# A change to a kernel

A Trainium2 kernel in Tile. Each change is traced through the code before it is run; then its result is given, and at the end why.

## The inputs

From the reference program:

~~~python
D_MODEL = 1024
BATCH = 1
SEQ = 256
DEPTH = 2
GRID_W = 64
CTX_LEN = 256
D_FF = 2816
N_SUB = 3
N_MOD = 3 * N_SUB
FFN_HALF = 0.5
NORM_EPS = 1e-6
ROPE_THETA = 10000.0
DEEP_ALPHA = (2 * DEPTH) ** 0.25
DEEP_BETA = (8 * DEPTH) ** -0.25
A_HEADS = 8
A_KV = 2
A_HD = 64
WINDOW = 128
BLOCK = 128
B_HEADS = 4
B_DK = 128
B_DV = 128
CONV_K = 5
CHUNK = 64
C_HEADS = 8
C_KV = 2
C_HD = 128
Q_BLOCK = 128
N_EVEN = (DEPTH + 1) // 2
N_ODD = DEPTH // 2
A_Q = A_HEADS * A_HD
A_KVW = A_KV * A_HD
B_QK = B_HEADS * B_DK
B_VW = B_HEADS * B_DV
B_QKV = 2 * B_QK + B_VW
AB_SIZES = (A_Q, A_KVW, A_KVW, B_QKV, B_VW, B_HEADS, B_HEADS, B_HEADS, B_HEADS)
AB_IN = A_Q + 2 * A_KVW + B_QKV + B_VW + 4 * B_HEADS
AB_OUT = A_Q + B_VW
C_IN = C_HEADS * C_HD + 2 * C_KV * C_HD
C_OUT = C_HEADS * C_HD
kernel_name = 'hybrid_dit_window_delta_axial_gqa'
_drawn_inputs = setup_inputs
def setup_inputs(seed: int = 0) -> dict:
    key = jax.random.key(seed)
    ks = jax.random.split(key, 24)
    f32 = jnp.float32
    nrm = lambda k, shape, sc: jax.random.normal(k, shape, f32) * sc
    dt = jnp.exp(jax.random.uniform(ks[13], (N_EVEN, 2, B_HEADS), f32, np.log(1e-3), np.log(1e-1)))
    return {
        'x': nrm(ks[0], (BATCH, SEQ, D_MODEL), 1.0),
        'c': nrm(ks[1], (BATCH, D_MODEL), 1.0),
        'ctx': nrm(ks[2], (BATCH, CTX_LEN, D_MODEL), 1.0),
        'c_ctx': nrm(ks[3], (D_MODEL,), 1.0),
        'ada_w': nrm(ks[4], (DEPTH, D_MODEL, N_MOD * D_MODEL), 0.5 * D_MODEL ** -0.5),
        'ada_b': nrm(ks[5], (DEPTH, N_MOD * D_MODEL), 0.02),
        'ln_g': 1.0 + nrm(ks[6], (DEPTH, N_SUB, D_MODEL), 0.02),
        'ln_b': nrm(ks[7], (DEPTH, N_SUB, D_MODEL), 0.02),
        'ffn_w_gu': nrm(ks[8], (DEPTH, 2, D_MODEL, 2 * D_FF), D_MODEL ** -0.5),
        'ffn_w_down': nrm(ks[9], (DEPTH, 2, D_FF, D_MODEL), DEEP_BETA * D_FF ** -0.5),
        'ab_w_in': nrm(ks[10], (N_EVEN, D_MODEL, AB_IN), D_MODEL ** -0.5),
        'ab_conv_w': nrm(ks[11], (N_EVEN, CONV_K, B_QKV), CONV_K ** -0.5),
        'ab_a_log': jnp.log(jax.random.uniform(ks[12], (N_EVEN, 2, B_HEADS), f32, 1.0, 16.0)),
        'ab_dt_bias': dt + jnp.log(-jnp.expm1(-dt)),
        'ab_gnorm': 1.0 + nrm(ks[14], (N_EVEN, B_DV), 0.02),
        'ab_sink': nrm(ks[15], (N_EVEN, A_HEADS), 0.5),
        'ab_w_out': nrm(ks[16], (N_EVEN, AB_OUT, D_MODEL), DEEP_BETA * AB_OUT ** -0.5),
        'c_w_in': nrm(ks[17], (N_ODD, D_MODEL, C_IN), D_MODEL ** -0.5),
        'c_q_norm': 1.0 + nrm(ks[18], (N_ODD, C_HD), 0.02),
        'c_k_norm': 1.0 + nrm(ks[19], (N_ODD, C_HD), 0.02),
        'c_w_out': nrm(ks[20], (N_ODD, C_OUT, D_MODEL), DEEP_BETA * C_OUT ** -0.5),
    }
def setup_inputs(seed=0):
    import zlib
    import numpy as np
    out = dict(_drawn_inputs(seed))
    spreads = {}
    factors = {'ctx': 5.439,
     'c_ctx': 2.86,
     'ada_b': 7.157,
     'ab_a_log': 7.827,
     'ab_dt_bias': 4.274,
     'ab_gnorm': 29.69,
     'ab_sink': 64.0,
     'c_q_norm': 25.892,
     'c_k_norm': 24.262}
    for name, (base, spread) in spreads.items():
        noise = np.random.default_rng([zlib.crc32(name.encode()), seed]).standard_normal(out[name].shape)
        drawn = base * np.exp(spread * noise) if base else spread * noise
        out[name] = __import__('jax').numpy.asarray(drawn.astype(out[name].dtype))
    for name, factor in factors.items():
        out[name] = (out[name] * factor).astype(out[name].dtype)
    return out
~~~

## The kernel

This version passes the check below. Parts that the changes do not touch are left out, as marked.

~~~python
from contextlib import ExitStack, contextmanager
import numpy as np
import concourse.bass as bass
import concourse.tile as tile
from concourse import mybir
from concourse._compat import with_exitstack
from concourse.masks import make_identity
F32 = mybir.dt.float32
F32R = mybir.dt.float32r
AF = mybir.ActivationFunctionType
ALU = mybir.AluOpType
AX = mybir.AxisListType
PSUM = bass.MemoryType.PSUM
DRAM = bass.MemoryType.DRAM
D = 1024
KD = 8
TOK = 512
LAT = 256
DFF = 2816
NFF = 22
# ... lines 21 to 28 stand in the diff
    def __init__(self, ctx, tc, io):
        self.ctx, self.tc, self.nc, self.io = ctx, tc, tc.nc, io
        pool = lambda name, bufs=1, **kw: ctx.enter_context(tc.tile_pool(name=name, bufs=bufs, **kw))
        self.pool = pool
        self.const = pool("const")
        self.res = pool("res")
        self.dram = pool("dram", space=DRAM)
        self.wr_bufs, self.ws_bufs = WR_BUFS, WS_BUFS
        self.dbg = None
# ... lines 38 to 46 stand in the diff
        return self.ps.tile([128, 512], F32, tag=tag, name=name or tag, bufs=self.ps_bufs[tag])
    def setup(self):
        nc, c, io = self.nc, self.const, self.io
        self.ident = c.tile([128, 128], F32, name="ident")
        make_identity(nc, self.ident)
        self.mhalf = c.tile([128, 16], F32, name="mhalf")
        nc.gpsimd.memset(self.mhalf, -0.5)
        self.phalf = c.tile([128, 16], F32, name="phalf")
        nc.gpsimd.memset(self.phalf, 0.5)
        self.st = c.tile([128, KD, 32], F32, name="st")
        nc.gpsimd.memset(self.st, 0.0)
        self.cols = c.tile([128, 18, KD, 2], F32, name="cols")
        self.lncol = c.tile([128, 2, 6, KD], F32, name="lncol")
        self.r = self.res.tile([128, 4, D], F32, tag="r", name="r")
        self.new_ht()
        self.gsc = self.dram.tile([6, 2, D], F32, name="gsc")
        cc = c.tile([16, 128], F32, name="cc")
        nc.sync.dma_start(out=cc[0:8], in_=io["c"].rearrange("a (k p) -> (a k) p", p=128))
        nc.sync.dma_start(out=cc[8:16], in_=io["c_ctx"].rearrange("(k p) -> k p", p=128))
        nc.scalar.activation(out=cc, in_=cc, func=AF.Silu)
        pt = self.bank("x")
        nc.tensor.transpose(out=pt[:, 0:16], in_=cc, identity=self.ident[:16, :16])
        nc.vector.tensor_copy(
            out=self.st[:, :, 0:2], in_=pt[:, 0:16].rearrange("p (j k) -> p k j", j=2)
        )
        lg = c.tile([96, 128], F32, name="lg")
        nc.scalar.dma_start(out=lg[0:48], in_=io["ln_g"].rearrange("a b (k p) -> (a b k) p", p=128))
        nc.scalar.dma_start(out=lg[48:96], in_=io["ln_b"].rearrange("a b (k p) -> (a b k) p", p=128))
        pt = self.bank("x")
        nc.tensor.transpose(out=pt[:, 0:96], in_=lg, identity=self.ident[:96, :96])
        nc.vector.tensor_copy(out=self.lncol.rearrange("p a b k -> p (a b k)"), in_=pt[:, 0:96])
    def ada_steps(self, u, startup=False):
        nc, io = self.nc, self.io
# ... lines 80 to 82 left out
        def begin():
            br = self.adp.tile([128, 512], F32, tag="br", name="br", bufs=1)
            nc.gpsimd.memset(br, 0.0)
            for g in range(4):
                l, s = ls[g // 2]
                o = s * D + (g % 2) * 512
                nc.gpsimd.dma_start(
                    out=br[32 * g:32 * g + 2, :], in_=io["ada_b"][l, o:o + 512].partition_broadcast(2)
                )
            state["br"] = br
            state["pt"] = self.bank("x", "pada")
        def step(k):
            if k == 0:
                begin()
            if startup and k >= 2 and k < 6:
                wa = self.wts.tile([128, 2048], F32, tag="wr", name="wa", bufs=self.wr_bufs)
            else:
                wa = self.adp.tile([128, 2048], F32, tag="wa", name="wa", bufs=2)
            aw = io["ada_w"]
            if ls[0][0] == ls[1][0]:
                l, s = ls[0]
                nc.sync.dma_start(out=wa, in_=aw[l, k * 128:(k + 1) * 128, s * D:s * D + 2048])
            else:
                for h, (l, s) in enumerate(ls):
                    nc.sync.dma_start(
                        out=wa[:, h * D:(h + 1) * D], in_=aw[l, k * 128:(k + 1) * 128, s * D:(s + 1) * D]
                    )
            for g in range(4):
                nc.tensor.matmul(
                    out=state["pt"][32 * g:32 * g + 32, :],
                    lhsT=self.st[:, k, :],
# ... lines 114 to 118 left out
        def end():
            rows = self.adp.tile([128, 512], F32, tag="rows", name="rows", bufs=1)
            nc.vector.tensor_tensor(out=rows, in0=state["pt"], in1=state["br"], op=ALU.add)
            if any(m % 3 != 2 for m in mats):
                pt2 = self.bank("x", "padat")
# ... lines 124 to 133 left out
            for mi, m in enumerate(mats):
# ... lines 135 to 141 left out
    def load_gate(self, sub, lat_only=False):
        nc = self.nc
        self.gate = self.row.tile([128, 2, D], F32, tag="gate", name="gate", bufs=1)
        for j in range(1 if lat_only else 2):
            nc.gpsimd.dma_start(
                out=self.gate[:, j, :], in_=self.gsc[sub, j, :].partition_broadcast(128)
            )
# ... lines 149 to 155 stand in the diff
        nc = self.nc
        m = 3 * sub
        shift, scale = self.cols[:, m], self.cols[:, m + 1]
        A = self.const.tile([128, KD, 2], F32, tag="mA", name="mA", bufs=2)
        B = self.const.tile([128, KD, 2], F32, tag="mB", name="mB", bufs=2)
        nc.vector.tensor_scalar(out=A, in0=scale, scalar1=1.0, scalar2=None, op0=ALU.add)
        if sub == 0:
            nc.vector.tensor_copy(out=B, in_=shift)
        else:
            g = self.lncol[:, 0, sub - 1].unsqueeze(2).to_broadcast([128, KD, 2])
            b = self.lncol[:, 1, sub - 1].unsqueeze(2).to_broadcast([128, KD, 2])
            nc.vector.tensor_tensor(out=B, in0=A, in1=b, op=ALU.mult)
            nc.vector.tensor_tensor(out=B, in0=B, in1=shift, op=ALU.add)
            nc.vector.tensor_tensor(out=A, in0=A, in1=g, op=ALU.mult)
        self.mA, self.mB = A, B
    def transpose_tb(self, j):
        nc = self.nc
        t0 = j * LAT
        for k2 in range(KD // 2):
            pt = self.bank("dn", "ptr")
            for kk in range(2):
                k = 2 * k2 + kk
                for tb in range(2):
                    nc.tensor.transpose(
                        out=pt[:, kk * 256 + tb * 128:kk * 256 + tb * 128 + 128],
                        in_=self.r[:, 2 * j + tb, k * 128:(k + 1) * 128],
                        identity=self.ident,
                    )
            for kk in range(2):
                k = 2 * k2 + kk
                src = pt[:, kk * 256:(kk + 1) * 256]
                a, b = self.mA[:, k, j:j + 1], self.mB[:, k, j:j + 1]
                hi, lo = self.hi[:, k, t0:t0 + LAT], self.lo[:, k, t0:t0 + LAT]
                h32 = self.row.tile([128, LAT], F32, tag="h32", name="h32", bufs=3)
                if kk == 0:
                    nc.scalar.activation(out=hi, in_=src, func=AF.Identity, scale=a, bias=b)
                    nc.vector.tensor_scalar(out=h32, in0=src, scalar1=a, scalar2=b, op0=ALU.mult, op1=ALU.add)
                    eng = nc.gpsimd
                else:
# ... lines 195 to 201 stand in the diff
        st = self.const.tile([128, 2, 6], F32, tag="bns", name="bns", bufs=4)
        for h in range(2):
            nc.vector.bn_stats(out=st[:, h, :], in_=x[:, h * 512:(h + 1) * 512])
        mv = self.const.tile([128, 4], F32, tag="mv", name="mv", bufs=4)
        nc.vector.bn_aggr(out=mv[:, 0:2], in_=st)
        nc.vector.tensor_scalar(out=mv[:, 2:3], in0=mv[:, 1:2], scalar1=EPS, scalar2=None, op0=ALU.add)
        nc.gpsimd.tensor_tensor(out=mv[:, 3:4], in0=mv[:, 2:3], in1=self.mhalf[:, 0:1], op=ALU.pow)
# ... lines 209 to 218 stand in the diff
        t = self.wts.tile([128, 2048], F32, tag="wr", name="wr", bufs=self.wr_bufs)
        v = t[:, 0:a * b].rearrange("p (a b) -> p a b", a=a)
        (eng or self.nc.sync).dma_start(out=v, in_=src)
        return v
    def split_w(self, raw):
        a, b = raw.shape[1], raw.shape[2]
        nc = self.nc
        hi = self.wts.tile([128, 1024], F32R, tag="wh", name="wh", bufs=self.ws_bufs)
        lo = self.wts.tile([128, 1024], F32R, tag="wl", name="wl", bufs=self.ws_bufs)
        hv = hi[:, 0:a * b].rearrange("p (a b) -> p a b", a=a)
        lv = lo[:, 0:a * b].rearrange("p (a b) -> p a b", a=a)
        nc.scalar.activation(out=hv, in_=raw, func=AF.Copy)
        nc.vector.tensor_tensor(out=lv, in0=raw, in1=hv.bitcast(F32), op=ALU.subtract)
        return hv, lv
# ... lines 233 to 237 left out
    def proj(self, pt, hv, lv, rg, m=128):
        t0, t1 = rg
        for k in range(KD):
            self.mm3(
                pt[0:m, t0:t1], (hv[:, k, 0:m], lv[:, k, 0:m]),
                (self.hi[:, k, t0:t1], self.lo[:, k, t0:t1]), k == 0, k == KD - 1,
            )
    def ffn(self, sub, lat_only=False, fill=()):
        nc, io, tc = self.nc, self.io, self.tc
        l, i = sub // 3, (sub % 3) // 2
        wgu = io["ffn_w_gu"][l, i].rearrange("(k p) f -> p k f", p=128)
        wdn = io["ffn_w_down"][l, i].rearrange("(k p) f -> p k f", p=128)
        NT = LAT if lat_only else TOK
# ... lines 251 to 288 stand in the diff
            for k0 in range(0, nk, 4):
                n = min(4, nk - k0)
                raw = self.load_w(w[:, k0:k0 + n, dh * 512:(dh + 1) * 512])
                for a in range(0, n, 2):
                    b = min(a + 2, n)
# ... lines 294 to 309 stand in the diff
        rv = self.r[:, t, ds]
        tm = self.row.tile([128, 512], F32, tag="tm", name="tm", bufs=2)
        nc.vector.scalar_tensor_tensor(
            out=tm, in0=pt, scalar=mul, in1=self.gate[:, t // 2, ds], op0=ALU.mult, op1=ALU.mult
        )
        if first:
            nc.vector.scalar_tensor_tensor(out=rv, in0=rv, scalar=ALPHA, in1=tm, op0=ALU.mult, op1=ALU.add)
        else:
            nc.vector.tensor_tensor(out=rv, in0=rv, in1=tm, op=ALU.add)
    def load_x(self):
# ... lines 320 to 355 stand in the diff
        nc.vector.tensor_copy(out=self.identR, in_=self.ident)
        self.maskR = c.tile([P, 2, P], F32R, name="maskR")
        self.tri = c.tile([P, 2, P], F32, name="tri")
        tmp = self.tmp("m")[:, 0:P]
        for d in range(2):
            sg = 1 if d == 0 else -1
            nc.gpsimd.memset(tmp, 0.0)
            nc.gpsimd.affine_select(
                out=tmp, in_=tmp, pattern=[[sg, P]], compare_op=ALU.is_ge, fill=-1e30, base=0, channel_multiplier=-sg,
            )
            nc.vector.tensor_copy(out=self.maskR[:, d], in_=tmp)
            nc.gpsimd.memset(self.tri[:, d], 1.0)
            nc.gpsimd.affine_select(
                out=self.tri[:, d], in_=self.tri[:, d],
                pattern=[[sg, P]], compare_op=ALU.is_ge, fill=0.0, base=0, channel_multiplier=-sg,
# ... lines 371 to 374 left out
        V = nc.vector
# ... lines 376 to 378 left out
        cw = self.tmp("m")[0:60, 0:P]
        nc.scalar.dma_start(out=cw, in_=io["ab_conv_w"][0].rearrange("j (k p) -> (j k) p", p=P))
        pt = self.bank("x", "pcw")
        nc.tensor.transpose(out=pt[:, 0:60], in_=cw, identity=self.ident[:60, :60])
        self.cw = c.tile([P, 5, 12], F32, name="cwc")
        nc.vector.tensor_copy(out=self.cw.rearrange("p j k -> p (j k)"), in_=pt[:, 0:60])
        self.hd = c.tile([P, 2, 8], F32, name="hd")
        nc.gpsimd.dma_start(out=self.hd[:, 0], in_=io["ab_a_log"][0].rearrange("d h -> (d h)").partition_broadcast(P))
        nc.gpsimd.dma_start(out=self.hd[:, 1], in_=io["ab_dt_bias"][0].rearrange("d h -> (d h)").partition_broadcast(P))
        self.gn = c.tile([P, 1], F32, name="gn")
        nc.gpsimd.dma_start(out=self.gn, in_=io["ab_gnorm"][0].rearrange("(p o) -> p o", o=1))
        self.sink = c.tile([P, 8], F32, name="sink")
# ... lines 391 to 397 stand in the diff
        return self.tp.tile([128, 512], F32, tag=tag, name=tag, bufs=self.tp_bufs[tag])
    def sm(self, shape, name):
        return self.abc.tile(shape, F32, name=name)
    def ab_gates(self, w):
        nc, P = self.nc, 128
        sm = self.sm
        raw = self.load_w(w[:, :, 2816:2832])
        hv, lv = self.split_w(raw)
        pt = self.bank("x", "pg")
        self.proj(pt, hv, lv, (0, TOK), m=16)
        gf = self.tmp("m")[0:16, :]
        nc.vector.tensor_copy(out=gf, in_=pt[0:16, :])
        pt = self.bank("x", "pgt")
        for tb in range(4):
# ... lines 412 to 416 left out
        V = nc.vector
        sh = [P, 4, 8]
        y, u, s, q, beta, g = (sm(sh, n) for n in ("gy", "gu", "gs", "gq", "beta", "gg"))
        bc = lambda v: v.unsqueeze(1).to_broadcast(sh)
        nc.scalar.activation(out=beta, in_=gt[:, :, 0:8], func=AF.Exp, scale=-1.0)
        V.tensor_tensor(out=y, in0=gt[:, :, 8:16], in1=bc(self.hd[:, 1]), op=ALU.add)
        V.scalar_tensor_tensor(out=u, in0=y, scalar=-1.0, in1=y, op0=ALU.mult, op1=ALU.min)
# ... lines 424 to 426 left out
        V.tensor_scalar(out=beta, in0=beta, scalar1=1.0, scalar2=None, op0=ALU.add)
        V.reciprocal(out=beta, in_=beta)
        V.tensor_scalar(out=s, in0=u, scalar1=2.0, scalar2=None, op0=ALU.add)
        V.reciprocal(out=s, in_=s)
        V.tensor_tensor(out=s, in0=s, in1=u, op=ALU.mult)
        V.tensor_tensor(out=u, in0=s, in1=s, op=ALU.mult)
        V.tensor_scalar(out=q, in0=u, scalar1=1.0 / 19, scalar2=None, op0=ALU.mult)
        for n in (17, 15, 13, 11, 9, 7, 5, 3):
            V.scalar_tensor_tensor(out=q, in0=q, scalar=1.0 / n, in1=u, op0=ALU.add, op1=ALU.mult)
        V.scalar_tensor_tensor(out=q, in0=q, scalar=1.0, in1=s, op0=ALU.add, op1=ALU.mult)
        V.tensor_scalar(out=y, in0=y, scalar1=0.0, scalar2=None, op0=ALU.max)
        V.scalar_tensor_tensor(out=y, in0=q, scalar=2.0, in1=y, op0=ALU.mult, op1=ALU.add)
        V.scalar_tensor_tensor(out=g, in0=y, scalar=-1.0, in1=bc(ea), op0=ALU.mult, op1=ALU.mult)
        self.beta = beta
        pt = self.bank("x", "pgc")
# ... lines 442 to 455 left out
        V.tensor_tensor(out=self.ekt, in0=gl, in1=gc, op=ALU.subtract)
# ... lines 457 to 459 left out
        V.tensor_scalar(out=self.negegc, in0=self.negegc, scalar1=-1.0, scalar2=None, op0=ALU.mult)
        self.gc = gc
        pt = self.bank("x", "pgr")
        for tb in range(4):
            nc.tensor.transpose(out=pt[0:8, tb * P:(tb + 1) * P], in_=gc[:, tb, :], identity=self.ident)
        self.gr = self.abc.tile([64, 512], F32R, name="gr")
        nc.gpsimd.memset(self.gr.bitcast(F32), 0.0)
        V.tensor_copy(out=self.gr[0:8, :], in_=pt[0:8, :])
        V.tensor_tensor(
            out=self.gr[32:40, :], in0=pt[0:8, :], in1=self.gr[0:8, :].bitcast(F32), op=ALU.subtract
        )
    def ab_conv(self, pt, ch, dst):
        nc = self.nc
        a = self.tmp("cacc")
        w = lambda j: self.cw[:, j, ch:ch + 1]
        nc.scalar.activation(out=a, in_=pt, func=AF.Copy, scale=w(2))
        av = a.rearrange("p (s t) -> p s t", s=2)
        pv = pt.rearrange("p (s t) -> p s t", s=2)
        for j in (0, 1, 3, 4):
            o = j - 2
            t0, t1 = max(0, -o), LAT - max(0, o)
            nc.vector.scalar_tensor_tensor(
                out=av[:, :, t0:t1], in0=pv[:, :, t0 + o:t1 + o], scalar=w(j), in1=av[:, :, t0:t1],
                op0=ALU.mult, op1=ALU.add,
            )
        return nc.scalar.activation(out=dst, in_=a, func=AF.Silu)
    def ab_tok(self, src, name):
        pt = self.bank("x", name)
        for tb in range(4):
# ... lines 489 to 492 left out
    def ab_ssq(self, pt, out):
        nc = self.nc
        sq = self.tmp("sq")
        nc.scalar.activation(out=sq, in_=pt, func=AF.Square)
        nc.vector.tensor_reduce(out=out, in_=sq.rearrange("p (t x) -> p t x", t=4), axis=AX.X, op=ALU.add)
    def ab_pow(self, out, in_, e, scale=None):
        nc = self.nc
        n = int(np.prod(in_.shape[1:]))
        ex = {-0.5: self.mhalf, 0.5: self.phalf}[e]
        nc.gpsimd.tensor_tensor(out=out, in0=in_, in1=ex[:, 0:n].rearrange("p (t h) -> p t h", h=in_.shape[2]), op=ALU.pow)
    def mixer_ab(self):
        nc, io, tc, P = self.nc, self.io, self.tc, 128
        V = nc.vector
        w = io["ab_w_in"][0].rearrange("(k p) f -> p k f", p=P)
        L = self.long
        self.ab_setup()
        self.ab_gates(w)
        skT = L.tile([P, 4, TOK], F32, name="skT")
        sqT = L.tile([P, 2, 4, TOK], F32, name="sqT")
        skt = L.tile([P, 4, 4, P], F32, name="skt")
        vt = L.tile([P, 4, 4, P], F32, name="vt")
        zT = L.tile([P, 4, TOK], F32, name="zT")
# ... lines 515 to 518 left out
        def chunks(c0, fn):
            for p in range(2):
                raw = self.load_w(w[:, :, c0 + 256 * p:c0 + 256 * p + 256])
                for x in range(2):
                    hv, lv = self.split_w(raw[:, :, x * P:(x + 1) * P])
                    pt = self.bank("pm", "pproj")
                    self.proj(pt, hv, lv, (0, TOK))
                    fn(2 * p + x, pt)
        def on_k(h, pt):
            silus.append(self.ab_conv(pt, 4 + h, skT[:, h, :]))
            pk = self.ab_tok(skT[:, h, :], "pkt")
            nc.scalar.activation(out=skt[:, :, h, :], in_=pk.rearrange("p (t x) -> p t x", t=4), func=AF.Copy)
            self.ab_ssq(pk, ssk[:, :, h])
        def on_q(h, pt):
            silus.append(self.ab_conv(pt, h, sqT[:, 0, h, :]))
# ... lines 534 to 545 left out
        V.tensor_scalar(out=ssk, in0=ssk, scalar1=EPS, scalar2=None, op0=ALU.add)
        self.ab_pow(rk, ssk, -0.5)
        self.ab_pow(rki, ssk, 0.5)
        V.tensor_tensor(out=rk, in0=rk, in1=rk, op=ALU.mult)
# ... lines 550 to 554 left out
        V.tensor_tensor(out=aek, in0=a2, in1=self.ekt, op=ALU.mult)
        chunks(768, on_q)
        V.tensor_scalar(out=ssq, in0=ssq, scalar1=EPS, scalar2=None, op0=ALU.add)
        self.ab_pow(rq, ssq, -0.5)
        V.tensor_scalar(out=rq, in0=rq, scalar1=float(P) ** -0.5, scalar2=None, op0=ALU.mult)
# ... lines 560 to 608 left out
        W = self.sp.tile([P, 32, 32], F32, tag="ws", name="W", bufs=2)
        X = self.sp.tile([P, 32, 32], F32, tag="ws", name="X", bufs=2)
# ... lines 611 to 625 left out
    def ab_rest_proj(self):
        nc, io, P = self.nc, self.io, 128
        V = nc.vector
# ... lines 629 to 643 left out
        kk = [self.abc.tile([P, 2, 2, P], F32, name=f"kk{i}") for i in range(1)]
# ... lines 645 to 661 left out
        for p in (2, 0, 1):
            raw = self.load_w(w[:, :, 256 * p:256 * p + 256])
            ws = [self.split_w(raw[:, 4 * x:4 * x + 4, :]) for x in range(2)]
            pts = []
# ... lines 666 to 704 left out
    def attn_a(self):
        nc, P = self.nc, 128
        V = nc.vector
        for tb in (2, 3, 0, 1):
            sl = slice(tb * P, (tb + 1) * P)
            k0 = 0 if tb < 2 else LAT
            nk = TOK - k0
            nb = nk // P
            for c in range(4):
                pO = self.bank("o", "pOa")
                for half in range(2):
# ... lines 716 to 728 left out
                    st = self.abc.tile([P, 8], F32, tag="ast", name="ast", bufs=4)
# ... lines 730 to 760 left out
    def delta_inverse(self):
        nc, P = self.nc, 128
        V = nc.vector
# ... lines 764 to 766 left out
            t = self.wts.tile([P, 4, 4, P], F32, tag="wr", name=f"Xd{d}", bufs=AB_WR)
# ... lines 768 to 775 left out
        for h in range(4):
            for d in range(2):
# ... lines 778 to 792 left out
                N = self.tmp("N")
                nc.scalar.activation(out=N, in_=pN, func=AF.Copy)
                Z = xT
                for it in range(3):
                    pZ = self.bank("n", "pZ")
# ... lines 798 to 802 left out
                    Zn = C if it == 2 else self.tmp("Z").rearrange("p (t x) -> p t x", t=4)
                    V.tensor_tensor(
                        out=Zn, in0=xT, in1=pZ.rearrange("p (t x) -> p t x", t=4), op=ALU.subtract
                    )
                    Z = Zn
    def delta_scan(self):
        nc, P = self.nc, 128
        V = nc.vector
        hs = lambda t, h: t[:, h * P:(h + 1) * P]
        order = ((2, 3, 0, 1), (3, 2, 1, 0))
        S = [None, None]
        Sd = []
        pO, cnt = {}, {}
        zero = self.abc.tile([P, P], F32R, name="zeroR")
        V.tensor_scalar(out=zero, in0=self.ident, scalar1=0.0, scalar2=None, op0=ALU.mult)
        for s in range(4):
            for d in range(2):
                tb = order[d][s]
                sl = slice(tb * P, (tb + 1) * P)
                if tb not in pO:
                    pO[tb] = self.bank("O", f"pO{tb}")
# ... lines 824 to 831 left out
                else:
                    pk = self.bank("ks", "pks")
                    z = self.tmp("z")
                    for h in range(4):
                        nc.tensor.matmul(out=hs(pk, h), lhsT=self.skT[:, h, sl], rhs=hs(S[d], h), start=True, stop=True)
                    for h in range(4):
                        V.scalar_tensor_tensor(
                            out=hs(z, h), in0=hs(pk, h), scalar=self.negegc[:, tb, us[h]:us[h] + 1],
                            in1=self.vt[:, tb, h, :], op0=ALU.mult, op1=ALU.add,
# ... lines 841 to 846 left out
                pY = self.bank("y", "pY")
                va, vs = self.tmp("va"), self.tmp("vs")
                for h in range(4):
                    nc.tensor.matmul(out=hs(pY, h), lhsT=self.AT[:, us[h], tb, :], rhs=hs(z, h), start=True, stop=True)
                for h in range(4):
# ... lines 852 to 856 left out
                    nc.scalar.activation(
                        out=hs(va, h), in_=hs(pY, h), func=AF.Copy, scale=self.a2[:, tb, us[h]:us[h] + 1]
                    )
                if s < 3:
                    pS = self.bank("u", "pSu")
                    for h in range(4):
                        nc.tensor.matmul(out=hs(pS, h), lhsT=self.skt[:, tb, h, :], rhs=hs(vs, h), start=True, stop=True)
                    if s == 0:
                        Sd.append(self.sp.tile([P, 2, TOK], F32, tag="ws", name=f"S{d}", bufs=2))
# ... lines 866 to 868 left out
                    else:
                        for h in range(4):
                            V.scalar_tensor_tensor(
                                out=hs(Sn, h), in0=hs(S[d], h), scalar=self.egl[:, tb, us[h]:us[h] + 1],
                                in1=hs(pS, h), op0=ALU.mult, op1=ALU.add,
# ... lines 874 to 881 left out
                if cnt[tb] == 2:
                    self.delta_out(tb, pO.pop(tb))
    def delta_out(self, tb, pO):
        nc, P = self.nc, 128
        V = nc.vector
        sl = slice(tb * P, (tb + 1) * P)
        p3 = pO.rearrange("p (h x) -> p h x", h=4)
        sq = self.tmp("o")
        nc.scalar.activation(out=sq, in_=pO, func=AF.Square)
        st = self.abc.tile([P, 3, 4], F32, tag="dst", name="dst", bufs=2)
        V.tensor_reduce(out=st[:, 0], in_=sq.rearrange("p (h x) -> p h x", h=4), axis=AX.X, op=ALU.add)
        rq = self.rq[:, tb, :]
        V.tensor_tensor(out=st[:, 1], in0=rq, in1=rq, op=ALU.mult)
        V.tensor_tensor(out=st[:, 0], in0=st[:, 0], in1=st[:, 1], op=ALU.mult)
        V.tensor_scalar(out=st[:, 0], in0=st[:, 0], scalar1=1.0 / P, scalar2=EPS, op0=ALU.mult, op1=ALU.add)
        nc.gpsimd.tensor_tensor(out=st[:, 1], in0=st[:, 0], in1=self.mhalf[:, 0:4], op=ALU.pow)
        V.tensor_tensor(out=st[:, 2], in0=st[:, 1], in1=rq, op=ALU.mult)
        o = self.tmp("o")
        V.tensor_tensor(
            out=o.rearrange("p (h x) -> p h x", h=4), in0=p3, in1=st[:, 2].unsqueeze(2).to_broadcast([P, 4, P]),
            op=ALU.mult,
        )
        pt = self.bank("ks", "pOT")
        for h in range(4):
            nc.tensor.transpose(out=pt[:, h * P:(h + 1) * P], in_=o[:, h * P:(h + 1) * P], identity=self.ident)
        z = self.tmp("o")
# ... lines 908 to 910 left out
        nc.scalar.activation(out=z, in_=z, func=AF.Silu)
        o2 = self.tmp("o")
        V.scalar_tensor_tensor(out=o2, in0=pt, scalar=self.gn, in1=z, op0=ALU.mult, op1=ALU.mult)
        nc.scalar.activation(
            out=self.hi[:, 4:8, sl], in_=o2.rearrange("p (h x) -> p h x", h=4), func=AF.Copy
        )
        V.tensor_tensor(
            out=self.lo[:, 4:8, sl], in0=o2.rearrange("p (h x) -> p h x", h=4),
            in1=self.hi[:, 4:8, sl].bitcast(F32), op=ALU.subtract,
        )
    def ab_phase(self, sub=1):
        tc, nc, io = self.tc, self.nc, self.io
        P = 128
        self.xs = self.dram.tile([P, 4, D], F32, name="xs")
        self.scr_out = self.dram.tile([8, 4, 4, 32, 32], F32, name="scr_out")
        self.scr_in = self.dram.tile([8, 4, 4, 32, 32], F32, name="scr_in")
# ... lines 927 to 934 stand in the diff
            self.new_ht()
            with self.psum(s=3, p=2, o=1, n=2), self.temps(pexp=2, pT=2, xdt=1, N=2, Z=2):
                self.attn_a()
                self.delta_inverse()
# ... lines 939 to 952 stand in the diff
            self.tc.add_manual_dep(
                ins, o.ins.name,
                mybir.DependencyInfo(mybir.DependencyClass.NoSync, mybir.DependencyReason.DATA),
                reason="activation table order",
            )
    def mixer_c(self):
        nc, io, P = self.nc, self.io, 128
        V = nc.vector
        w = io["c_w_in"][0].rearrange("(k p) f -> p k f", p=P)
        L = self.long
        qT = L.tile([P, 8, LAT], F32, name="qT")
        kT = L.tile([P, 2, TOK], F32, name="kT")
        vt = L.tile([P, 4, 2, P], F32, name="vtok")
        gam = L.tile([P, 2, P], F32, name="gam")
        nc.gpsimd.dma_start(out=gam[:, 0], in_=io["c_q_norm"][0].partition_broadcast(P))
        nc.gpsimd.dma_start(out=gam[:, 1], in_=io["c_k_norm"][0].partition_broadcast(P))
        rope = L.tile([P, 2, 2, 64], F32, name="ropec")
        nc.gpsimd.dma_start(out=rope, in_=io["rope_c"].rearrange("(t p) c f -> p t c f", p=P))
        def norm_rot(pt, tb, which):
            p3 = pt[:, 0:256].rearrange("p (h x) -> p h x", h=2)
            st = L.tile([P, 3, 2], F32, tag="cst", name="cst", bufs=4)
            sq = self.tmp("csq")[:, 0:256]
            nc.scalar.activation(out=sq, in_=pt[:, 0:256], func=AF.Square)
            V.tensor_reduce(out=st[:, 0], in_=sq.rearrange("p (h x) -> p h x", h=2), axis=AX.X, op=ALU.add)
            V.tensor_scalar(out=st[:, 1], in0=st[:, 0], scalar1=1.0 / P, scalar2=EPS, op0=ALU.mult, op1=ALU.add)
            nc.gpsimd.tensor_tensor(out=st[:, 2], in0=st[:, 1], in1=self.mhalf[:, 0:2], op=ALU.pow)
            x = self.tmp("cx")
            xn = x[:, 0:256].rearrange("p (h x) -> p h x", h=2)
            V.tensor_tensor(out=xn, in0=p3, in1=st[:, 2].unsqueeze(2).to_broadcast([P, 2, P]), op=ALU.mult)
# ... lines 982 to 987 left out
            t = self.tmp("ct")
            t1, t2, t3, t4 = (t[:, 128 * i:128 * i + 128].rearrange("p (h x) -> p h x", h=2) for i in range(4))
            x1, x2 = xn[:, :, 0:64], xn[:, :, 64:128]
            V.tensor_tensor(out=t1, in0=x1, in1=co, op=ALU.mult)
            V.tensor_tensor(out=t2, in0=x2, in1=si, op=ALU.mult)
            V.tensor_tensor(out=t3, in0=x1, in1=si, op=ALU.mult)
            V.tensor_tensor(out=t4, in0=x2, in1=co, op=ALU.mult)
# ... lines 995 to 1001 stand in the diff
            pts = []
            for tb in range(ntb):
                sl = slice(tb * P, (tb + 1) * P)
                pts.append(self.bank("pm", "pct"))
                for k in range(KD):
                    hv, lv = ws[k // 4]
                    self.mm3(
                        pts[tb][:, 0:256], (self.hi[:, k, sl], self.lo[:, k, sl]),
                        (hv[:, k % 4, :], lv[:, k % 4, :]), k == 0, k == KD - 1,
                    )
                if p == 5:
                    nc.scalar.activation(
                        out=vt[:, tb].rearrange("p h x -> p (h x)"), in_=pts[tb][:, 0:256], func=AF.Copy
                    )
                    continue
                o = norm_rot(pts[tb], tb, 1 if p == 4 else 0)
                pT = self.bank("x", "pcT")
# ... lines 1019 to 1024 left out
        for h in range(8):
            kv = h // 4
            for tb in range(2):
                sl = slice(tb * P, (tb + 1) * P)
                s = self.bank("s", "pSc")
                nc.tensor.matmul(out=s, lhsT=qT[:, h, sl], rhs=kT[:, kv, :], start=True, stop=True)
                st = L.tile([P, 4], F32, tag="cst2", name="cst2", bufs=4)
                V.tensor_reduce(out=st[:, 0:1], in_=s, axis=AX.X, op=ALU.max)
                V.tensor_scalar(out=st[:, 1:2], in0=st[:, 0:1], scalar1=-sc, scalar2=None, op0=ALU.mult)
                pe = self.tmp("cpe")
                nc.scalar.activation(out=pe, in_=s, func=AF.Exp, scale=sc, bias=st[:, 1:2], accum_out=st[:, 2:3])
                V.reciprocal(out=st[:, 3:4], in_=st[:, 2:3])
                V.tensor_scalar(out=pe, in0=pe, scalar1=st[:, 3:4], scalar2=None, op0=ALU.mult)
                pP = self.bank("p", "pcP")
                for b in range(4):
                    nc.tensor.transpose(out=pP[:, b * P:(b + 1) * P], in_=pe[:, b * P:(b + 1) * P], identity=self.ident)
                pT = self.tmp("cpT")
                nc.scalar.activation(out=pT, in_=pP, func=AF.Copy)
                pO = self.bank("o", "pcO")
                for b in range(4):
                    nc.tensor.matmul(
                        out=pO[:, 0:P], lhsT=vt[:, b, kv, :], rhs=pT[:, b * P:(b + 1) * P], start=(b == 0), stop=(b == 3)
                    )
# ... lines 1048 to 1062 stand in the diff
    def pre():
        b.setup()
        b.load_x()
        for f in ada(0, True):
            f()
# ... lines 1068 to 1079 stand in the diff
]
def rope_table(head_dim):
    n = head_dim // 4
    inv = np.float32(10000.0) ** (-np.arange(n, dtype=np.float32) / np.float32(n))
    t = np.arange(LAT)
    ang = np.concatenate(
# ... lines 1086 to 1088 left out
def kernel(**inputs):
    import concourse.bacc as bacc
    from concourse.bass_utils import run_bass_kernel_spmd
    nc = bacc.Bacc("TRN2", target_bir_lowering=False, num_devices=1)
    arrays, io = {}, {}
    data = {name: np.ascontiguousarray(inputs[name]) for name in INS}
    data["rope_a"] = rope_table(64)
    data["rope_c"] = rope_table(128)
    for name, a in data.items():
# ... lines 1098 to 1104 stand in the diff
~~~

## The check

Each version is built for the chip and then run in the instruction-level simulator with its race detector on. The run must end, and the outputs must be finite and agree with the reference within bounds. A version can fail by a data race, a semaphore race, a deadlock, NaN or inf, wrong values, a read of memory that it has not written, or a refusal by the build. The simulator fills memory that was never written with NaN and refuses most reads of bytes that still belong to an earlier tile. Tile gives a tile its slot at its first write; tiles of one tag take their slots in the order in which the code first writes them, while other ready work may be reordered; a deadlock over slots is found when the kernel is built. The race detector takes semaphore waits and drains, with what follows from them, as order. Queue order serves between TensorE's matmuls and transposes, except in the row-tile case below; on another engine it does not order a compute instruction's write after an earlier compute instruction's read, whatever the distance. It also counts as data races, when nothing orders them, two engines on one PSUM bank and 32-partition quadrant, reads included; two matmuls from different row tiles of one tiling mode into one bank and quadrant; and two Pool instructions in which different Q7 cores both read or both write the same 16 partitions, the cores being counted from each operand's start partition. A wait on an engine's compute instruction covers its earlier compute instructions. Most reads of SBUF or PSUM bytes last written under another tensor's name are refused, padding included.

## Change 1, to the kernel above

~~~diff
--- before.py
+++ after.py
@@ -21,8 +21,8 @@
 HFF = 11
 EPS = 1e-6
 ALPHA = 4.0 ** 0.25
-WR_BUFS = 3
-WS_BUFS = 4
+WR_BUFS = 2
+WS_BUFS = 6
 AB_WR = 2
 AB_WS = 2
 class Backbone:
@@ -38,9 +38,11 @@
     def new_ht(self):
         self.hi = self.res.tile([128, KD, TOK], F32R, tag="hthi", name="ht_hi")
         self.lo = self.res.tile([128, KD, TOK], F32R, tag="htlo", name="ht_lo")
+    def phase_pool(self, name):
+        return self.tc.tile_pool(name=name, bufs=1, reuse_waits="tile")
     @contextmanager
     def psum(self, **bufs):
-        with self.tc.tile_pool(name="ps", bufs=1, space=PSUM) as self.ps:
+        with self.tc.tile_pool(name="ps", bufs=1, space=PSUM, reuse_waits="tile") as self.ps:
             self.ps_bufs = bufs
             yield
     def bank(self, tag, name=None):
@@ -149,7 +151,7 @@
     def load_ln(self, sub):
         nc, io = self.nc, self.io
         l, s = divmod(sub, 3)
-        self.lnr = self.row.tile([128, 2, D], F32, tag="lnr", name="lnr", bufs=1)
+        self.lnr = self.row.tile([128, 2, D], F32, tag="gate", name="lnr", bufs=1)
         nc.gpsimd.dma_start(out=self.lnr[:, 0, :], in_=io["ln_g"][l, s].partition_broadcast(128))
         nc.gpsimd.dma_start(out=self.lnr[:, 1, :], in_=io["ln_b"][l, s].partition_broadcast(128))
     def mod_cols(self, sub):
@@ -195,7 +197,9 @@
                     nc.scalar.activation(out=h32, in_=src, func=AF.Identity, scale=a, bias=b)
                     nc.vector.tensor_copy(out=hi, in_=h32)
                     eng = nc.vector
-                eng.tensor_tensor(out=lo, in0=h32, in1=hi.bitcast(F32), op=ALU.subtract)
+                ins = eng.tensor_tensor(out=lo, in0=h32, in1=hi.bitcast(F32), op=ALU.subtract)
+                last = ins if kk == 0 else last
+        return last
     def norm_tb(self, tb):
         nc = self.nc
         x = self.r[:, tb, :]
@@ -209,10 +213,11 @@
         nc.vector.tensor_scalar(
             out=x, in0=x, scalar1=mv[:, 0:1], scalar2=mv[:, 3:4], op0=ALU.subtract, op1=ALU.mult
         )
-    def affine_tb(self, tb):
+    def affine_tb(self, tb, after):
         nc = self.nc
         x = self.r[:, tb, :]
-        nc.gpsimd.tensor_tensor(out=x, in0=x, in1=self.lnr[:, 0, :], op=ALU.mult)
+        i = nc.gpsimd.tensor_tensor(out=x, in0=x, in1=self.lnr[:, 0, :], op=ALU.mult)
+        self.after(i, [after])
         nc.gpsimd.tensor_tensor(out=x, in0=x, in1=self.lnr[:, 1, :], op=ALU.add)
     def load_w(self, src, eng=None):
         a, b = src.shape[1], src.shape[2]
@@ -251,38 +256,46 @@
         fill = list(fill)
         fp = self.fp
         raws = {}
-        for half in range(2):
-            h_hi = fp.tile([128, HFF, NT], F32R, tag="hhi", name="hhi")
-            h_lo = fp.tile([128, HFF, NT], F32R, tag="hlo", name="hlo")
-            for c in range(HFF):
-                ch = half * HFF + c
-                p = ch // 2
-                if p not in raws:
-                    raws = {p: [self.load_w(wgu[:, :, o + 256 * p:o + 256 * p + 256]) for o in (0, DFF)]}
-                cc = (ch % 2) * 128
-                ranges = [(0, LAT), (LAT, TOK)] if ch < 1 and not lat_only else [(0, NT)]
-                ws = [self.split_w(raws[p][q][:, :, cc:cc + 128]) for q in range(2)]
-                pts = [self.bank("gu", f"pgu{q}") for q in range(2)]
+        def weights(ch):
+            p = ch // 2
+            if p not in raws:
+                raws.clear()
+                raws[p] = [self.load_w(wgu[:, :, o + 256 * p:o + 256 * p + 256]) for o in (0, DFF)]
+            cc = (ch % 2) * 128
+            return [self.split_w(raws[p][q][:, :, cc:cc + 128]) for q in range(2)]
+        def evac(c, pts):
+            sg = fp.tile([128, NT], F32, tag="sg", name="sg", bufs=2)
+            nc.scalar.activation(out=sg, in_=pts[0][:, :NT], func=AF.Silu)
+            nc.vector.tensor_tensor(out=sg, in0=sg, in1=pts[1][:, :NT], op=ALU.mult)
+            nc.scalar.activation(out=h_hi[:, c, :], in_=sg, func=AF.Copy)
+            nc.vector.tensor_tensor(out=h_lo[:, c, :], in0=sg, in1=h_hi[:, c, :].bitcast(F32), op=ALU.subtract)
+            for _ in range(2):
+                if fill:
+                    fill.pop(0)()
+        parts = ((0, 8), (8, 15), (15, 22))
+        for n, (c0, c1) in enumerate(parts):
+            h_hi = fp.tile([128, 8, NT], F32R, tag="hhi", name="hhi")
+            h_lo = fp.tile([128, 8, NT], F32R, tag="hlo", name="hlo")
+            c = c0
+            while c < c1:
+                chs = [c]
+                ranges = [(0, LAT), (LAT, TOK)] if c == 0 and not lat_only else [(0, NT)]
+                ws = [weights(ch) for ch in chs]
+                pts = [[self.bank("gu", f"pgu{q}") for q in range(2)] for ch in chs]
                 for rg in ranges:
-                    for q in range(2):
-                        self.proj(pts[q], ws[q][0], ws[q][1], rg)
-                sg = fp.tile([128, NT], F32, tag="sg", name="sg", bufs=2)
-                nc.scalar.activation(out=sg, in_=pts[0][:, :NT], func=AF.Silu)
-                nc.vector.tensor_tensor(out=sg, in0=sg, in1=pts[1][:, :NT], op=ALU.mult)
-                nc.scalar.activation(out=h_hi[:, c, :], in_=sg, func=AF.Copy)
-                nc.vector.tensor_tensor(
-                    out=h_lo[:, c, :], in0=sg, in1=h_hi[:, c, :].bitcast(F32), op=ALU.subtract
-                )
-                for _ in range(2):
-                    if fill:
-                        fill.pop(0)()
-            if half == 0:
+                    for x in range(len(chs)):
+                        for q in range(2):
+                            self.proj(pts[x][q], ws[x][q][0], ws[x][q][1], rg)
+                for x, ch in enumerate(chs):
+                    evac(ch - c0, pts[x])
+                c += len(chs)
+            if n == 0:
                 self.load_gate(sub, lat_only)
-            self.down(
-                wdn[:, half * HFF:(half + 1) * HFF, :], h_hi, h_lo, 0.5, half == 0, NT // 128, half == 1
-            )
-    def down(self, w, h_hi, h_lo, mul, first, ntb, last):
+            rest = self.down(wdn[:, c0:c1, :], h_hi, h_lo, 0.5, n == 0, NT // 128, n == len(parts) - 1)
+        return rest
+    def down(self, w, h_hi, h_lo, mul, first, ntb, last, kord=None):
         nk = w.shape[1]
+        rest = []
         for dh in range(2):
             pts = [self.bank("dn", f"pdn{t}") for t in range(ntb)]
             ws = []
@@ -294,16 +307,21 @@
                     hv, lv = self.split_w(raw[:, a:b, :])
                     ws += [(hv[:, x, :], lv[:, x, :]) for x in range(b - a)]
             order = [(kc, t) for kc in range(nk) for t in range(ntb)]
-            if last and dh == 1 and ntb == 4:
-                cut = nk - 5
-                order = [(kc, t) for kc in range(cut) for t in range(4)]
-                order += [(kc, t) for kc in range(cut, nk) for t in range(2)]
-                order += [(kc, t) for kc in range(cut, nk) for t in (2, 3)]
+            if last and dh == 1:
+                cut, g = nk - 5, max(ntb // 2, 1)
+                order = [(kc, t) for kc in range(cut) for t in range(ntb)]
+                for t0 in range(0, ntb, g):
+                    order += [(kc, t) for kc in range(cut, nk) for t in range(t0, t0 + g)]
             for kc, t in order:
                 sl = slice(t * 128, (t + 1) * 128)
                 self.mm3(pts[t], (h_hi[:, kc, sl], h_lo[:, kc, sl]), ws[kc], kc == 0, kc == nk - 1)
             for t in range(ntb):
-                self.add_y(pts[t], t, dh, mul, first)
+                f = lambda t=t, pt=pts[t], dh=dh: self.add_y(pt, t, dh, mul, first)
+                if last and dh == 1 and t >= 2:
+                    rest.append(f)
+                else:
+                    f()
+        return rest
     def add_y(self, pt, t, dh, mul, first):
         nc = self.nc
         ds = slice(dh * 512, (dh + 1) * 512)
@@ -320,36 +338,51 @@
         nc, io = self.nc, self.io
         nc.scalar.dma_start(out=self.r[:, 0:2, :], in_=io["x"][0].rearrange("(t p) d -> p t d", p=128))
         nc.scalar.dma_start(out=self.r[:, 2:4, :], in_=io["ctx"][0].rearrange("(t p) d -> p t d", p=128))
-    def boundary(self, sub, streams=(0, 1)):
-        self.load_ln(sub)
+    def boundary(self, sub, rest=(), streams=(0, 1), affine=(0, 1), fill=()):
         self.mod_cols(sub + 1)
         for j in streams:
+            if j == 1:
+                for f in fill:
+                    f()
+                for f in rest:
+                    f()
             for tb in (2 * j, 2 * j + 1):
                 self.norm_tb(tb)
-            self.transpose_tb(j)
-        for j in streams:
+            last = self.transpose_tb(j)
+        self.load_ln(sub)
+        for j in affine:
             for tb in (2 * j, 2 * j + 1):
-                self.affine_tb(tb)
+                self.affine_tb(tb, last)
     def finish(self, sub, out):
         nc = self.nc
+        V = nc.vector
         self.load_ln(sub)
         for tb in range(2):
-            self.norm_tb(tb)
             x = self.r[:, tb, :]
-            nc.vector.tensor_tensor(out=x, in0=x, in1=self.lnr[:, 0, :], op=ALU.mult)
-            nc.vector.tensor_tensor(out=x, in0=x, in1=self.lnr[:, 1, :], op=ALU.add)
-            nc.sync.dma_start(out=out[0, tb * 128:(tb + 1) * 128, :], in_=x)
+            st = self.const.tile([128, 2, 6], F32, tag="bns", name="bns", bufs=4)
+            for h in range(2):
+                V.bn_stats(out=st[:, h, :], in_=x[:, h * 512:(h + 1) * 512])
+            mv = self.const.tile([128, 4], F32, tag="mv", name="mv", bufs=4)
+            V.bn_aggr(out=mv[:, 0:2], in_=st)
+            V.tensor_scalar(out=mv[:, 2:3], in0=mv[:, 1:2], scalar1=EPS, scalar2=None, op0=ALU.add)
+            nc.gpsimd.tensor_tensor(out=mv[:, 3:4], in0=mv[:, 2:3], in1=self.mhalf[:, 0:1], op=ALU.pow)
+            V.scalar_tensor_tensor(
+                out=x, in0=x, scalar=mv[:, 0:1], in1=self.lnr[:, 0, :], op0=ALU.subtract, op1=ALU.mult
+            )
+            for h in range(2):
+                xh = x[:, h * 512:(h + 1) * 512]
+                V.scalar_tensor_tensor(
+                    out=xh, in0=xh, scalar=mv[:, 3:4], in1=self.lnr[:, 1, h * 512:(h + 1) * 512],
+                    op0=ALU.mult, op1=ALU.add,
+                )
+                nc.sync.dma_start(out=out[0, tb * 128:(tb + 1) * 128, h * 512:(h + 1) * 512], in_=xh)
     def ffn_phase(self, sub, fill=(), lat_only=False, pre=None, post=None):
-        tc = self.tc
-        with tc.tile_pool(name=f"wts{sub}", bufs=1) as self.wts, tc.tile_pool(
-            name=f"row{sub}", bufs=1
-        ) as self.row, tc.tile_pool(name=f"ada{sub}", bufs=1) as self.adp, tc.tile_pool(
-            name=f"ffn{sub}", bufs=1
-        ) as self.fp, self.psum(gu=3, x=1, dn=4):
+        with self.phase_pool("wts") as self.wts, self.phase_pool("ada") as self.adp, \
+                self.phase_pool("ffn") as self.fp, self.phase_pool("row") as self.row, \
+                self.psum(gu=3, x=1, dn=4):
             if pre:
                 pre()
-            self.ffn(sub, lat_only, fill)
-            post()
+            post(self.ffn(sub, lat_only, fill))
     def ab_setup(self):
         nc, io, c, P = self.nc, self.io, self.abc, 128
         self.identR = c.tile([P, P], F32R, name="identR")
@@ -391,7 +424,7 @@
         nc.gpsimd.dma_start(out=self.sink, in_=io["ab_sink"][0].partition_broadcast(P))
     @contextmanager
     def temps(self, **bufs):
-        with self.tc.tile_pool(name="tmp", bufs=1) as self.tp:
+        with self.phase_pool("tmp") as self.tp:
             self.tp_bufs = bufs
             yield
     def tmp(self, tag):
@@ -927,8 +960,8 @@
         self.zscr = self.dram.tile([4, P, TOK], F32, name="zscr")
         nc.sync.dma_start(out=self.xs, in_=self.r)
         self.wr_bufs, self.ws_bufs = AB_WR, AB_WS
-        with tc.tile_pool(name="abw", bufs=1) as self.wts, tc.tile_pool(name="abl", bufs=1) as self.long, \
-                tc.tile_pool(name="abc", bufs=1) as self.abc, tc.tile_pool(name="abs", bufs=1) as self.sp:
+        with self.phase_pool("abw") as self.wts, self.phase_pool("abl") as self.long, \
+                self.phase_pool("abc") as self.abc, self.phase_pool("abs") as self.sp:
             with self.psum(pm=2, x=2, g=1, q=1, r=2), self.temps(cacc=2, sq=1, vT=1, eg=1, E=2, sT=1, m=2):
                 self.mixer_ab()
                 self.ab_rest_proj()
@@ -939,14 +972,14 @@
             with self.psum(O=2, ks=2, y=2, u=2), self.temps(z=2, va=2, vs=2, o=3):
                 self.delta_scan()
         self.wr_bufs, self.ws_bufs = WR_BUFS, WS_BUFS
-        with tc.tile_pool(name="aow", bufs=1) as self.wts, tc.tile_pool(name="aor", bufs=1) as self.row, \
+        with self.phase_pool("aow") as self.wts, self.phase_pool("aor") as self.row, \
                 self.psum(gu=3, x=1, dn=4):
             self.r = self.res.tile([P, 4, D], F32, tag="r", name="r")
             nc.sync.dma_start(out=self.r, in_=self.xs)
             self.load_gate(sub)
-            self.down(io["ab_w_out"][0].rearrange("(k p) f -> p k f", p=P), self.hi, self.lo, 1.0, True, 4, True)
+            rest = self.down(io["ab_w_out"][0].rearrange("(k p) f -> p k f", p=P), self.hi, self.lo, 1.0, True, 4, True)
             self.new_ht()
-            self.boundary(sub)
+            self.boundary(sub, rest)
     def after(self, inst, others):
         ins = inst.ins
         for o in others:
@@ -995,7 +1028,7 @@
             V.tensor_tensor(out=ov[:, :, 0:64], in0=t1, in1=t2, op=ALU.subtract)
             V.tensor_tensor(out=ov[:, :, 64:128], in0=t3, in1=t4, op=ALU.add)
             return o
-        for p in (4, 5, 0, 1, 2, 3):
+        for p in (0, 1, 2, 3, 4, 5):
             ntb = 2 if p < 4 else 4
             raw = self.load_w(w[:, :, 256 * p:256 * p + 256])
             ws = [self.split_w(raw[:, 4 * x:4 * x + 4, :]) for x in range(2)]
@@ -1048,15 +1081,15 @@
                 self.split_o(h, sl, pO[:, 0:P])
     def c_phase(self, sub=4):
         tc, io = self.tc, self.io
-        with tc.tile_pool(name="cw", bufs=1) as self.wts, tc.tile_pool(name="cl", bufs=1) as self.long, \
+        with self.phase_pool("cw") as self.wts, self.phase_pool("cl") as self.long, \
                 self.temps(csq=2, cx=3, ct=2, cpe=3, cpT=3), self.psum(pm=2, x=1, s=2, p=2, o=1):
             self.mixer_c()
-        with tc.tile_pool(name="cow", bufs=1) as self.wts, tc.tile_pool(name="cor", bufs=1) as self.row, \
+        with self.phase_pool("cow") as self.wts, self.phase_pool("cor") as self.row, \
                 self.psum(gu=3, x=1, dn=4):
             self.load_gate(sub, True)
             self.down(io["c_w_out"][0].rearrange("(k p) f -> p k f", p=128), self.hi, self.lo, 1.0, True, 2, True)
             self.new_ht()
-            self.boundary(sub, (0,))
+            self.boundary(sub, streams=(0,), affine=(0,))
 def build(ctx, tc, io, out):
     b = Backbone(ctx, tc, io)
     ada = b.ada_steps
@@ -1068,12 +1101,12 @@
         b.mod_cols(0)
         for j in (0, 1):
             b.transpose_tb(j)
-    b.ffn_phase(0, fill=ada(1) + ada(2) + ada(3) + ada(4), pre=pre, post=lambda: b.boundary(0))
+    b.ffn_phase(0, fill=ada(1) + ada(2) + ada(3) + ada(4), pre=pre, post=lambda r: b.boundary(0, r))
     b.ab_phase()
-    b.ffn_phase(2, fill=ada(5) + ada(6), post=lambda: b.boundary(2))
-    b.ffn_phase(3, fill=ada(7) + ada(8), post=lambda: b.boundary(3))
+    b.ffn_phase(2, fill=ada(5) + ada(6), post=lambda r: b.boundary(2, r))
+    b.ffn_phase(3, fill=ada(7) + ada(8), post=lambda r: b.boundary(3, r, affine=(0,)))
     b.c_phase()
-    b.ffn_phase(5, lat_only=True, post=lambda: b.finish(5, out))
+    b.ffn_phase(5, lat_only=True, post=lambda r: b.finish(5, out))
 INS = [
     "x", "c", "ctx", "c_ctx", "ada_w", "ada_b", "ln_g", "ln_b", "ffn_w_gu", "ffn_w_down", "ab_w_in", "ab_conv_w",
     "ab_a_log", "ab_dt_bias", "ab_gnorm", "ab_sink", "ab_w_out", "c_w_in", "c_q_norm", "c_k_norm", "c_w_out",
@@ -1098,7 +1131,7 @@
         arrays[f"in_{name}_dram"] = a
         io[name] = nc.dram_tensor(f"in_{name}_dram", a.shape, mybir.dt.from_np(a.dtype), kind="ExternalInput").ap()
     out = nc.dram_tensor("out_0_dram", (1, LAT, D), F32, kind="ExternalOutput").ap()
-    with tile.TileContext(nc) as tc, ExitStack() as ctx:
+    with tile.TileContext(nc, schedule_with_timeline_sim=True) as tc, ExitStack() as ctx:
         build(ctx, tc, io, out)
     r = run_bass_kernel_spmd(nc, [arrays], core_ids=[0])
     return r.results[0]["out_0_dram"]
~~~

### Trace

1. The hunks in order.
- WR_BUFS 3→2, WS_BUFS 4→6: tags "wr" (8 KiB a slot), "wh"/"wl" (4 KiB a slot each).
- phase_pool and psum: new keyword reuse_waits="tile" on every phase pool.
- load_ln: lnr moves to tag "gate", bufs=1, shape [128,2,D].
- transpose_tb returns the last kk==0 subtract (GpSimd).
- affine_tb gets a NoSync edge after that instruction.
- ffn: three parts (0,8),(8,15),(15,22); hhi/hlo become [128,8,NT]; down returns deferred add_y closures.
- down: reorder with cut = nk-5; add_y for t≥2 deferred when last and dh==1.
- boundary: runs rest before stream 1, load_ln moves to the end, affine list.
- finish: fused normalisation, half-row stores.
- ffn_phase, temps, ab_phase, c_phase: phase_pool; rest passed on.
- mixer_c: p order (0..5).
- build: boundary(3, affine=(0,)); schedule_with_timeline_sim=True.

2. New keywords. `reuse_waits="tile"` and `schedule_with_timeline_sim=True` have no definition among the printed lines. They remain an unresolved risk, most of all for bytes reused across phase pools.

3. Does wr=2 deadlock in the gate/up loop? weights(ch) loads two raws per p, one at column offset 0 and one at DFF. p=0 takes both slots; ch 0 and ch 1 split from them. p=1's two loads need the slots, released once ch 1's four split instructions have read them. Those splits precede p=1 in the code and need only wh/wl slots. No cycle here.

4. Part edges. Part 0 ends at ch 7 (p=3 finished), so both wr slots are free for down's loads. Part 1 covers ch 8..14. ch 14 gives p=7, and `raws[7]` is loaded: two "wr" tiles, written at ch 14. Part 2 starts at ch 15: `p = ch // 2` = 7, `if p not in raws` is false, so ch 15 splits from the same two tiles with cc=128. Between ch 14 and ch 15 the code runs `self.down(wdn[:, 8:15, :], ...)`.

5. What does that down need? `raw = self.load_w(w[:, k0:k0 + n, dh * 512:(dh + 1) * 512])` allocates `tag="wr", bufs=self.wr_bufs`. With nk=7 there are loads at k0=0 (n=4) and k0=4 (n=3), for each dh: four wr tiles. In ffn_phase wr_bufs is WR_BUFS = 2; ab_phase resets to it as well. Both slots are held by raws[7][0] and raws[7][1], whose last readers are ch 15's split_w. So the first down load, call it D1, gets a slot only after one of ch 15's splits has run.

6. Can ch 15's split run ahead of down? It writes new "wh" and "wl" tiles. Tiles of one tag are first written in code order. In the code, down's `hv, lv = self.split_w(raw[:, a:b, :])` tiles come before ch 15's: eight wh tiles (a=0,2 for k0=0; a=0,2 for k0=4; twice). The first of them is written by `nc.scalar.activation(out=hv, in_=raw, func=AF.Copy)`, which reads D1. The chain is: D1 needs a wr slot; the slot needs ch 15's split; ch 15's wh tile comes after down's wh tiles; down's first wh tile needs D1. Six ws slots do not help, since the order of first writes binds, not the count. This is a closed cycle.

7. Reconciling with the passing code. There HFF=11, so half 0 ended at ch 10 (p=5) and ch 11 reused raws[5] across down in the same way. Two slots were held, and the third of WR_BUFS=3 served down's loads one at a time. The change removes that third slot while the odd boundary 15 keeps a pair alive across a down. The cycle arises in the first ffn_phase(0), at n=1, and again in every ffn, lat_only included.

8. Startup use of "wr". `startup and k >= 2 and k < 6` takes four wr tiles in ada(0, True), each read by its own matmuls into the single "x" bank. They rotate through two slots in order and come before the ffn loads in the code. This adds no earlier cycle.

9. wh/wl in down. nk=8 gives four wh tiles per dh, so one dh pass has at most four live even in the reordered tail (cut=3 for nk=8; cut=2 for nk=7: kc 2..6 use tiles holding kc 2-3, 4-5, 6). Six slots cover it. Indices: h_hi[:, c-c0] runs 0..7 or 0..6, and down reads kc<nk only, so the unwritten column 7 is never read.

10. Shared "gate" tag. In boundary, load_ln now follows rest, whose add_y calls are the gate's last readers; lnr takes the slot after them. In finish, lat_only gives ntb=2, rest empty, all add_y precede load_ln. The row pool closes per phase, and affine reads lnr within it. The order is consistent.

11. Deferred add_y and "dn" banks (4). pts[2], pts[3] stay live; pts[0], pts[1] are freed by their immediate add_y. transpose_tb(0) rotates four "ptr" tiles through two free banks, each freed by its own readers. add_y for t=2,3 reads r[:,2:4] before norm_tb(2), norm_tb(3) in code order. For ntb=2: g=1, order covers each (kc,t) once with kc==0 first and kc==nk-1 last per t. Sound.

12. `last = ins if kk == 0 else last`: kk=0 comes first, so last is bound, and it is a GpSimd instruction like the affine multiply. The edge points backwards in code order and makes no cycle by itself.

13. affine=(0,) at boundary(3): the context rows of r are unused afterwards, as c_phase's down has ntb=2 and ffn 5 is lat_only; the transposed hi/lo come from normalised r with mA/mB folding g and b. finish computes ((x−mean)·g)·rstd+b, the same value; both SBUF inputs start at partition 0.

14. mixer_c order: attention reads kT and vt after the whole p loop, so writing them last changes no value; each p uses one wr tile and two wh tiles.

15. Space in the ffn phase: wr drops 8 KiB, wh/wl gain 16 KiB, hhi/hlo drop from 44 to 32 KiB, lnr drops 8 KiB. Net −12 KiB.

16. Weighing. The slot cycle of steps 4 to 6 holds on every schedule, since it follows from two wr slots and the first-write order of "wh"; it is found at build, before any run. The unknown keywords of step 2 rank below it as merely possible. The version is expected to fail with a deadlock over the "wr" slots at the down between ch 14 and ch 15.

Verdict before the run: it deadlocks (chance of passing: 6 in 100).

### Result

The version deadlocked.

~~~text
DeadlockException: Deadlock detected!
Tile lnr_2920 (needed by I-2921, InstDMACopy from kernel.py::155) is waiting for a slot of tag 'gate' of pool 'row' (bufs=1); all of that tag's slots are held by gate_965.
Tile wr_1802 (needed by I-1803, InstDMACopy from kernel.py::226) is waiting for a slot of tag 'wr' (without tag= or offset=, a tile's tag is its name) of pool 'wts' (bufs=2); all of that tag's slots are held by wr_1717, wr_1719.
If the tiles on a line above must be live at the same time, raise bufs= for their tag or give some of them another tag.
  line 1134, in kernel: with tile.TileContext(nc, schedule_with_timeline_sim=True) as tc, ExitStack() as ctx:
~~~

## Trying a fix

Steps 4 to 6 found this: wr_1802 is the first `down` load after chunk 14, and wr_1717 and wr_1719 are `raws[7]`. lnr_2920 waits on gate_965 only downstream of that. With two "wr" slots and the pair kept cached across `down`, every part must end on a whole pair; 16 does, and the 8-row tiles allow it.

~~~diff
--- before.py
+++ after.py
@@ -273,5 +273,5 @@
                 if fill:
                     fill.pop(0)()
-        parts = ((0, 8), (8, 15), (15, 22))
+        parts = ((0, 8), (8, 16), (16, 22))
         for n, (c0, c1) in enumerate(parts):
             h_hi = fp.tile([128, 8, NT], F32R, tag="hhi", name="hhi")
~~~

With edges 8, 16 and 22 both chunks of every pair are split before `down` loads, so two wr slots suffice. The parts have 8, 8 and 6 chunks, within the 8-row tiles, and `cut` becomes 1 in the last. At most four of six wh slots are live, and no tile grows. The remaining risk is a fault hidden behind the deadlock: the undefined `reuse_waits` and timeline scheduling, the space of the attention phase with six wh/wl slots, or the shared gate slot. Chance of passing: 80 in 100.

The patched version passed the check.

The run confirms, in the simulator and not on a chip, that whole-pair edges cure the deadlock without adding any order. The `gate` line vanished with it, although `load_ln` was left alone, so that wait was a consequence. Two "wr" slots, six "wh"/"wl" slots and the three parts stay; only the 8, 7, 7 split is given up. The try's four of six "wh" slots is the number of tiles that one `dh` pass of `down` writes at most, not a bound on the live slots: splits that run ahead may fill all six. The printed `down` calls outside `ffn` span no cached pair, so they need no mending.

## Why change 1 failed

The deciding rule comes from the check's description of Tile: tiles of one tag are first written in code order. A reader that must also write a later tile of "wh" therefore cannot run ahead of `down` to free a "wr" slot. Before the change `WR_BUFS = 3` left one slot beside the pair kept over the odd edge at 11, and `down` needs one load at a time.

On a chip. The build stops while the instructions are being ordered, so no program exists and nothing reaches a chip.

The trace in hindsight. Steps 4 to 6 hold and decided the case. The eight "wh" tiles of step 6 and the net −12 KiB of step 15 recount correctly.

Step 10 did not foresee the `gate` line of the message. The patched version passed with the shared tag and `load_ln` unchanged, so that wait was downstream of the "wr" stall. Step 2's doubt is settled for the check: the patched version keeps `reuse_waits="tile"` and `schedule_with_timeline_sim=True`. Step 8 rested on left-out lines, the `rhs` of the `ada_steps` matmuls.

To carry over. When a change lowers `bufs` of a tag or moves a loop split, list the tiles of that tag that stay cached across the split (here a pair keyed by `ch // 2` across an odd edge) and add the tiles of that tag in between that must be live at once (here one, since `down` splits each load before the next; so three slots served and two do not). If the sum exceeds `bufs` and the releasing reader must write a tile of a tag that the code in between writes first, with a write that itself needs the blocked tile, the build deadlocks.
